# A change to a kernel

A Trainium2 kernel in raw Bass. Each change is traced through the code before it is run; then its result is given, and at the end why.

## The inputs

From the reference program:

~~~python
D_MODEL = 1024
BATCH = 1
SEQ = 256
DEPTH = 2
BLOCK = 128
MLA_HEADS = 8
MLA_NOPE = 64
MLA_ROPE = 32
MLA_V = 64
MLA_Q_RANK = 256
MLA_KV_RANK = 128
ROPE_BASE = 10000.0
CONV_CH = 256
CONV_GROUPS = 4
CONV_WIDTH = 31
SWA_HEADS = 4
SWA_KV_HEADS = 2
SWA_HEAD_DIM = 64
WINDOW = 128
MLA_OUT = MLA_HEADS * MLA_V
SWA_OUT = SWA_HEADS * SWA_HEAD_DIM
D_MIX = MLA_OUT + CONV_CH + SWA_OUT
IN_SPLITS = (MLA_Q_RANK, MLA_KV_RANK, MLA_ROPE, 2 * CONV_CH,
             SWA_HEADS * SWA_HEAD_DIM, SWA_KV_HEADS * SWA_HEAD_DIM, SWA_KV_HEADS * SWA_HEAD_DIM)
D_IN = 256 + 128 + 32 + 512 + 256 + 128 + 128
N_SUBKEYS = 128
N_EXPERTS = N_SUBKEYS * N_SUBKEYS
PEER_HEADS = 8
PEER_QDIM = 256
PEER_TOPK = 16
DN_ALPHA = (2 * DEPTH) ** 0.25
DN_BETA = (8 * DEPTH) ** -0.25
EPS = 1e-6
ADA_SCALE = 0.1
kernel_name = "hybrid_mla_conformer_swa_peer_deepnorm"
_drawn_inputs = setup_inputs
def setup_inputs(seed: int = 0) -> dict:
    key = jax.random.key(seed)
    ks = jax.random.split(key, 32)
    f32 = jnp.float32
    L, D = DEPTH, D_MODEL
    def nrm(k, shape, scale):
        return jax.random.normal(k, shape, f32) * scale
    def gain(k, shape):
        return 1.0 + 0.02 * jax.random.normal(k, shape, f32)
    return {
        "x": nrm(ks[0], (BATCH, SEQ, D), 1.0),
        "c": nrm(ks[1], (BATCH, D), 1.0),
        "w_ada": nrm(ks[2], (L, D, 6 * D), ADA_SCALE * D ** -0.5),
        "b_ada": nrm(ks[3], (L, 6 * D), 0.02),
        "w_in": nrm(ks[4], (L, D, D_IN), D ** -0.5),
        "g_q": gain(ks[5], (L, MLA_Q_RANK)),
        "w_uq": nrm(ks[6], (L, MLA_Q_RANK, MLA_HEADS * (MLA_NOPE + MLA_ROPE)), MLA_Q_RANK ** -0.5),
        "g_kv": gain(ks[7], (L, MLA_KV_RANK)),
        "w_ukv": nrm(ks[8], (L, MLA_KV_RANK, MLA_HEADS * (MLA_NOPE + MLA_V)), MLA_KV_RANK ** -0.5),
        "w_dw": nrm(ks[9], (L, CONV_WIDTH, CONV_CH), CONV_WIDTH ** -0.5),
        "b_dw": nrm(ks[10], (L, CONV_CH), 0.02),
        "g_conv": gain(ks[11], (L, CONV_CH)),
        "b_conv": nrm(ks[12], (L, CONV_CH), 0.02),
        "w_pw": nrm(ks[13], (L, CONV_CH, CONV_CH), CONV_CH ** -0.5),
        "b_pw": nrm(ks[14], (L, CONV_CH), 0.02),
        "sinks": nrm(ks[15], (L, SWA_HEADS), 1.0),
        "w_o": nrm(ks[16], (L, D_MIX, D), DN_BETA * D_MIX ** -0.5),
        "g_ln1": gain(ks[17], (L, D)),
        "b_ln1": nrm(ks[18], (L, D), 0.02),
        "w_pq": nrm(ks[19], (L, D, PEER_HEADS * PEER_QDIM), D ** -0.5),
        "sub_keys": nrm(ks[20], (L, PEER_HEADS, 2, N_SUBKEYS, PEER_QDIM // 2), (PEER_QDIM // 2) ** -0.5),
        "u_tab": nrm(ks[21], (L, N_EXPERTS, D), D ** -0.5),
        "v_tab": nrm(ks[22], (L, N_EXPERTS, D), DN_BETA),
        "g_ln2": gain(ks[23], (L, D)),
        "b_ln2": nrm(ks[24], (L, D), 0.02),
    }
def setup_inputs(seed=0):
    import zlib
    import numpy as np
    out = dict(_drawn_inputs(seed))
    spreads = {}
    factors = {'g_q': 4.278, 'g_kv': 3.329, 'g_conv': 2.699, 'b_conv': 3.123, 'sinks': 5.752}
    for name, (base, spread) in spreads.items():
        noise = np.random.default_rng([zlib.crc32(name.encode()), seed]).standard_normal(out[name].shape)
        drawn = base * np.exp(spread * noise) if base else spread * noise
        out[name] = __import__('jax').numpy.asarray(drawn.astype(out[name].dtype))
    for name, factor in factors.items():
        out[name] = (out[name] * factor).astype(out[name].dtype)
    return out
~~~

## The kernel

This version passes the check below. Parts that the changes do not touch are left out, as marked.

~~~python
import concourse.bass as bass
from concourse import mybir
from concourse.alu_op_type import AluOpType as ALU
from contextlib import ExitStack
F32 = mybir.dt.float32
U32 = mybir.dt.uint32
ACT = mybir.ActivationFunctionType
AX = mybir.AxisListType
P = 128
LAYERS = 2
D = 1024
SEQ = 256
TB = SEQ // P
KC = D // P
Q_RANK, KV_RANK, ROPE, CONV, TAPS = 256, 128, 32, 256, 31
MH, NOPE, MV = 8, 64, 64
# ... lines 17 to 25 left out
PH, PK, TOPK, NSUB = 8, 128, 16, 128
# ... lines 27 to 29 left out
MLA_SCALE = float(QK) ** -0.5
SWA_SCALE = float(SD) ** -0.5
LOWEST = -3.0e38
MASKED = -1.0e30
SH1, SC1, GT1, SH2, SC2, GT2 = range(6)
G_LN1, B_LN1, G_LN2, B_LN2 = range(4)
# ... lines 36 to 38 left out
RUNS = P // TOKS
QUAD = 32
PER_QUAD = QUAD // TOKS
# ... lines 42 to 47 left out
C_ONES = C_IOTA + NCAND
# ... lines 49 to 51 left out
C_PICKROW = C_COLUMN + PER_QUAD * QUAD
# ... lines 53 to 56 left out
UR = 6
VR = 8
# ... lines 59 to 61 left out
ADA_N = 512
ADA_CHUNKS = 6 * D // ADA_N
ADA_C = ADA_N // P
COLS_B = 6 * KC
WIN_SLOTS = 5
WO_SLOTS = 4
WO_ORDER = (0, 1, 2, 3, 6, 7, 4, 5)
DIAGS = 9
TAP_STEP = 3
TAP_SLOT = 31.2
CONV_STEPS = CC * TAPS
# ... lines 73 to 82 stand in the diff
def wpq_loads():
    held, user, loads = {}, {}, []
    for g in range(TURNS):
        what = (g // (PH * TB), head_of(g))
# ... lines 87 to 94 left out
    return sum(1 for load in wpq_loads() if load[2] % 2 == b and load[0] <= g)
def win_place(m, k):
# ... lines 97 to 101 left out
    return b, sum(buffer(i, j) == b for i in range(m + 1) for j in range(KC) if (i, j) <= (m, k))
def ada_slot(c):
# ... lines 104 to 114 stand in the diff
    return (m + 1) * PH * TOPK + (LAG - 1 if m < BLOCKS - 1 else -20)
def bank_uses():
    uses = []
    def use(fill, take, *names):
        uses.extend((fill, take, name) for name in names)
# ... lines 120 to 127 stand in the diff
        for fill, take, names in (
                (5, 6, "xa"), (6, 7, "xb"), (8, 23, "p0 p1 p2"), (24, 24.5, "ra rb" if l else ""), (25, 26, "sq sk"),
# ... lines 130 to 140 left out
    for fill, take, name in sorted(uses, key=lambda u: u[0]):
        bank = min(range(3), key=lambda b: until[b])
# ... lines 143 to 146 left out
def in_slot_order(*jobs):
    ahead = [[next(job), n, job] for n, job in enumerate(jobs)]
    def upto(slot):
        while ahead:
            first = min(ahead, key=lambda a: (a[0], a[1]))
            if first[0] > slot:
                break
            try:
                first[0] = next(first[2])
            except StopIteration:
                ahead.remove(first)
    return upto
class Chain:
    def __init__(self, eng, sem):
        self.eng, self.sem, self.n = eng, sem, 0
# ... lines 162 to 164 left out
    def sync(self):
        if self.n:
            self.eng.wait_ge(self.sem, self.n)
def build(nc, x, c, w_ada, b_ada, w_in, g_q, w_uq, g_kv, w_ukv, w_dw, b_dw, g_conv, b_conv, w_pw,
          b_pw, sinks, w_o, g_ln1, b_ln1, w_pq, sub_keys, u_tab, v_tab, g_ln2, b_ln2, consts, out):
    ctx = ExitStack()
    with ctx:
# ... lines 172 to 174 left out
        ring = sb("ring", [P, UR + VR, D])
# ... lines 176 to 179 left out
        wo = sb("wo", [P, WO_SLOTS * D])
# ... lines 181 to 188 left out
        rowbuf = sb("rowbuf", [P, ADA_N])
        cdiag = sb("cdiag", [P, DIAGS, P])
        modc = sb("modc", [P, LAYERS, COLS_B])
        colT = sb("colT", [P, LAYERS * (COLS_B + 4 * KC)])
        lift = sb("lift", [P, KC])
        ccol = sb("ccol", [P, KC])
# ... lines 195 to 232 left out
        place = sb("place", [P, 2, RUNS, QUAD])
# ... lines 234 to 237 left out
        ones = cst[:, C_ONES:C_ONES + P]
        pick_rows = cst[:, C_PICKROW:C_PICKROW + 1]
# ... lines 240 to 245 left out
        def view(t, lo, *shape):
            n = 1
            for d in shape:
                n *= d
            ap = t[:, lo:lo + n]
            if len(shape) == 2:
                return ap.rearrange("p (a b) -> p a b", a=shape[0])
            if len(shape) == 3:
                return ap.rearrange("p (a b c) -> p a b c", a=shape[0], b=shape[1])
            return ap
        def rows(ap, parts, shape):
            return ap[0:parts].rearrange("p (a b) -> p a b", a=shape)
        def over(ap, n):
# ... lines 259 to 265 stand in the diff
        wpw = view(small, 2560, CC, CONV)
        raw_b, raw_ln = skT[0:LAYERS * COLS_B, 0, :], skT[0:4 * LAYERS * KC, 1, :]
        pT = view(win, 0, AH, 2, P)
# ... lines 269 to 278 left out
        S = view(rows3, 0, AH, 2 * P)
# ... lines 280 to 284 left out
        eq = view(junk, 0, TOPK // 2, NCAND)
        ring_all = ring[:, :, :].rearrange("p s n -> p (s n)")
        half_n = KC // 2 * ADA_N
# ... lines 288 to 307 stand in the diff
            return modc[:, l, part * KC + k:part * KC + k + 1]
        def ln_cols(which, l):
            lo = LAYERS * COLS_B + (which * LAYERS + l) * KC
            return colT[:, lo:lo + KC]
# ... lines 312 to 316 left out
            return j // CC, j % CC
        XN_ORDER = [(1, 0), (1, 1), (2, 0), (1, 2), (2, 1), (1, 3), (2, 2), (2, 3)]
# ... lines 319 to 325 stand in the diff
        q_made q_out qT_made qT_out s_made s_out picks_ready gate_out idx_ready idx_spread idx_turned vidx_ready
# ... lines 327 to 330 left out
        def full(eng, name):
            b, n = place_of[name]
            eng.wait_ge(s[f"bank_full{b}"], n + 1)
            return SHARED[b]
        def added(eng, c, half):
            eng.wait_ge(s["sums_ready"], 2 * c + half + 1)
        def out_of(name):
            return s[f"bank_out{place_of[name][0]}"]
# ... lines 339 to 344 left out
        def small_load(eng, l):
            got = s[f"small_in{l}"]
            eng.dma_start(wuq, w_uq[l].rearrange("(k p) n -> p k n", p=P)).then_inc(got, 16)
            eng.dma_start(wukv, w_ukv[l]).then_inc(got, 16)
            eng.dma_start(wpw, w_pw[l].rearrange("(k p) n -> p k n", p=P)).then_inc(got, 16)
            eng.dma_start(wdraw[0:1, :], b_dw[l:l + 1, :]).then_inc(got, 16)
            eng.dma_start(wdraw[1:1 + TAPS, :], w_dw[l]).then_inc(got, 16)
            eng.dma_start(cols[:, 0:2], g_q[l].rearrange("(k p) -> p k", p=P), allow_slow_non_contiguous=True).then_inc(got, 16)
            eng.dma_start(cols[:, 2:3], g_kv[l].rearrange("(k p) -> p k", p=P), allow_slow_non_contiguous=True).then_inc(got, 16)
            for j, w in enumerate((g_conv, b_conv, b_pw)):
# ... lines 355 to 360 stand in the diff
                for half in halves or range(2):
                    to, _ = ada_place(l, c, half)
                    rows_ = slice(half * (D // 2), (half + 1) * (D // 2))
                    src = w_ada[l, rows_, c * ADA_N:(c + 1) * ADA_N].rearrange("(k p) n -> p k n", p=P)
                    sp.dma_start(ada_places[to], src).then_inc(s[f"ada_in{to}"], 16)
            def win_load(m, k):
                to, _ = win_place(m, k)
                sp.dma_start(win_w[to], w_in[m // TB, k * P:(k + 1) * P, :]).then_inc(s[f"win_in{to}"], 16)
            def wpq_load(l, hd):
# ... lines 370 to 385 stand in the diff
                sp.dma_start(cst[:, :], consts).then_inc(s["consts_in"], 16)
                sp.dma_start(ccol[:, :], c.rearrange("b (k p) -> p (b k)", p=P), allow_slow_non_contiguous=True).then_inc(s["c_in"], 16)
                for k in range(4):
                    ada_load(0, k)
                sp.dma_start(xs[:, :, :], x[0].rearrange("(t p) d -> p t d", p=P)).then_inc(s["x_in"], 16)
                for k in range(KC):
# ... lines 392 to 422 stand in the diff
                sp.dma_start(sk_raw, sub_keys[0].rearrange("h q n d -> n (h q) d")).then_inc(s["skr_in"], 16)
            def input_weights(m, slot, after):
                yield slot
# ... lines 426 to 428 left out
                for k in range(WIN_SLOTS, KC):
                    yield BASE[m] + 9 + 2 * (k - WIN_SLOTS)
                    sp.wait_ge(s["win_used"], 3 * m + k - WIN_SLOTS + 1)
# ... lines 432 to 456 stand in the diff
                    sp.dma_start(last_rows[:, j, :], w[1:2, :].to_broadcast([P, D])).then_inc(s["ln_in"], 16)
            def query_weights():
                for g, l, hd, last in wpq_loads():
                    if last is not None:
                        yield TOPK * (last - 3) + 13
                        sp.wait_ge(s["q_made"], last + 1)
                        wpq_load(l, hd)
            def stores():
                for t in range(TB):
# ... lines 466 to 478 stand in the diff
        def _(pool):
# ... lines 480 to 500 left out
            for j, w in enumerate((g_ln1, b_ln1, g_ln2, b_ln2)):
                n = LAYERS * KC
# ... lines 503 to 515 stand in the diff
        def _(act):
            copy = nc.scalar.copy
            f = nc.scalar.activation
            chain = Chain(act, s["act_chain"])
            def normalise(to, src, st):
                chain(f(st[:, 2:3], st[:, 0:1], ACT.Sqrt))
                chain.sync()
                chain(f(st[:, 3:4], st[:, 1:2], ACT.Copy, scale=st[:, 2:3]))
                chain.sync()
                return f(to, src, ACT.Identity, scale=st[:, 2:3], bias=st[:, 3:4])
# ... lines 526 to 535 stand in the diff
                if not last:
# ... lines 537 to 539 left out
                    copy(h[:, 512:D], Y[1][:, :]).then_inc(s["y_out"], 1)
                yield gate_slot(m) + 1
                for n in range(2):
                    bank = full(act, (f"l{n}", m))
                    copy(grow[:, n * 512:(n + 1) * 512], bank[:, :]).then_inc(out_of((f"l{n}", m)), 1)
# ... lines 545 to 547 left out
            def mixing(m, b):
                l, t = divmod(m, TB)
# ... lines 550 to 556 stand in the diff
                        e = f(hT[:, kk, cut], bank[:, k * P:(k + 1) * P], ACT.Identity,
                              scale=mcol(l, SC1, kk), bias=mcol(l, SH1, kk))
                    if l:
                        for k in range(4):
                            kk = 4 * half + k
                            e = f(rT[:, kk, :], bank[:, k * P:(k + 1) * P], ACT.Identity,
                                  scale=ln_col(G_LN2, l - 1, kk), bias=ln_col(B_LN2, l - 1, kk))
                    e.then_inc(out_of((name, m)), 1)
                yield b + 23
                bank = full(act, ("p0", m))
                copy(proj[:, 0:PROJ_N], bank[:, 0:PROJ_N]).then_inc(out_of(("p0", m)), 1)
# ... lines 568 to 650 left out
                copy(hT[:, 0:4, cut], rows(bank, P, 4)).then_inc(out_of(("ot0", m)), 1)
                bank = full(act, ("ot1", m))
                copy(hT[:, 6:8, cut], rows(bank[:, 0:2 * P], P, 2)).then_inc(out_of(("ot1", m)), 1)
                yield b + 58
                for n in range(2):
                    bank = full(act, (f"g{n}", m))
                    copy(grow[:, n * 512:(n + 1) * 512], bank[:, :]).then_inc(out_of((f"g{n}", m)), 1)
                if SK_SLOT.get(m) == 75:
                    yield from keys_out(m, b)
                yield b + 76.75
# ... lines 661 to 667 stand in the diff
                          scale=mcol(l, SC2, kk), bias=mcol(l, SH2, kk))
                e.then_inc(s["h2T_out"], 1)
                for kk in range(KC):
                    e = f(rT[:, kk, :], banks[kk // 4][:, kk % 4 * P:(kk % 4 + 1) * P], ACT.Identity,
                          scale=ln_col(G_LN1, l, kk), bias=ln_col(B_LN1, l, kk))
                    if kk % 4 == 3:
                        e.then_inc(out_of(("na" if kk < 4 else "nb", m)), 1)
# ... lines 675 to 740 left out
            f(ccol[:, :], ccol[:, :], ACT.Silu).then_inc(s["cs_ready"], 1)
            def first_columns():
                yield BASE[0] + 1
                act.wait_ge(s["cols_made"], 1)
# ... lines 745 to 751 stand in the diff
                for k in range(TOPK):
                    upto(i * TOPK + k)
# ... lines 754 to 766 left out
        def _(dve):
            v = nc.vector
            chain = Chain(dve, s["dve_chain"])
            def statistics(src, n, st, at, done):
# ... lines 771 to 777 left out
                chain(v.tensor_scalar(st[:, at - 1:at], st[:, at - 1:at], EPS, None, ALU.add))
                chain(v.tensor_scalar(st[:, at + 1:at + 2], st[:, at - 2:at - 1], -1.0, None, ALU.mult))
# ... lines 780 to 840 stand in the diff
                yield b + 1
# ... lines 842 to 960 left out
            def convolution(m, b):
                yield b + 52.8
                bank = full(dve, ("cv", m))
                statistics(bank[:, 0:CONV], CONV, cstat, 8, s["conv_stats"])
# ... lines 965 to 1045 left out
            def placements(g):
                dve.wait_ge(s["coef_turned"], g + 1)
                for q in range(P // QUAD):
                    lo = q * PER_QUAD
                    e = v.tensor_tensor(place[:, g % 2, lo:lo + PER_QUAD, :], column_mask,
# ... lines 1051 to 1057 stand in the diff
                for k in range(TOPK):
                    if 0 <= i + 1 < TURNS:
# ... lines 1060 to 1071 left out
        def _(pe):
# ... lines 1073 to 1075 left out
            def fill(name):
                b, n = place_of[name]
                assert made[b] == n, name
                made[b] += 1
                if n:
                    pe.wait_ge(s[f"bank_out{b}"], n)
                return SHARED[b]
            def filled(e, name):
                e.then_inc(s[f"bank_full{place_of[name][0]}"], 1)
# ... lines 1085 to 1091 left out
            def turned(names, src):
                for n, name in enumerate(names):
                    bank = fill(name)
# ... lines 1095 to 1133 stand in the diff
                cut = slice(t * P, (t + 1) * P)
                for half, name in enumerate(("xa", "xb")):
# ... lines 1136 to 1138 left out
                    else:
                        pe.wait_ge(s["xn_out"], xn_count(2, m - TB))
                    bank = fill((name, m))
                    for k in range(4):
                        kk = 4 * half + k
# ... lines 1144 to 1267 left out
                filled(e, ("ot0", m))
                bank = fill(("ot1", m))
                for n in range(2):
# ... lines 1271 to 1282 stand in the diff
                    if j == 4:
                        taken(pe, ("ot1", m))
                    if j == 6:
                        taken(pe, ("pw", m))
                    for n in range(2):
                        e = mm(banks[n][:, :], hT[:, k, cut], wo_w[slot][:, n * 512:(n + 1) * 512],
# ... lines 1289 to 1295 stand in the diff
                yield b + 77
                pe.wait_ge(s["xn_out"], xn_count(1, m))
                turned((("na", m), ("nb", m)), lambda kk: xs[:, t, kk * P:(kk + 1) * P])
# ... lines 1299 to 1304 left out
            def convolution(m, b):
                t = m % TB
                yield b + TAP_SLOT
                conv = fill(("cv", m))
                for j in range(CONV_STEPS):
                    if j and j % TAP_STEP == 0:
                        yield b + TAP_SLOT + j // TAP_STEP
                    k, n = conv_step(j)
                    q = CONV_STEPS * m + j
                    if j == 0:
                        taken(pe, ("glu", m))
                        mm(conv[:, 0:CONV], ones[0:1, :], wdraw[0:1, :], start=True, stop=False)
                    pe.wait_ge(s["diag_ready"], q + 1)
                    mm(conv[:, n * P:(n + 1) * P], hc[:, n, k:k + P], cdiag[:, q % DIAGS, :],
                       start=False, stop=False).then_inc(s["diag_used"], 1)
                filled(mm(conv[:, 0:CONV], zero_row, any_row[:, 0:CONV], start=False, stop=True), ("cv", m))
                yield b + 54.2
                taken(pe, ("cv", m))
                bank = fill(("cr", m))
                for n in range(CC):
                    e = tr(bank[:, n * P:(n + 1) * P], crow[:, n * P:(n + 1) * P], ident)
                filled(e, ("cr", m))
                yield b + 55.6
                taken(pe, ("cr", m))
                bank = fill(("pw", m))
                for n in range(CC):
                    for k in range(CC):
                        e = mm(bank[:, n * P:(n + 1) * P], wpw[:, k, n * P:(n + 1) * P], hnT[:, k, :],
                               start=k == 0, stop=k == CC - 1)
                filled(e, ("pw", m))
# ... lines 1335 to 1400 left out
            def weigh(g, ks):
                for k in ks:
                    n = g * TOPK + k
                    pe.wait_ge(v_in[n % VR], 16 * (n // VR + 1))
# ... lines 1405 to 1411 stand in the diff
                    for k in ks:
                        lo = QUAD * (run_of(k) // PER_QUAD)
                        e = mm(Y[n][lo:lo + QUAD, :], place[:, g % 2, run_of(k), :],
                               ring[:, UR + (g * TOPK + k) % VR, n * 512:(n + 1) * 512],
                               start=g % PH == 0 and k < P // QUAD, stop=g % PH == PH - 1 and k >= TOPK - P // QUAD,
                               tile_position=(0, lo))
                        if n == 1:
                            e.then_inc(s["v_used"], 1)
            def first_columns():
                yield BASE[0] + 0.9
                pe.wait_ge(s["rows_in"], 16 * 5)
                tr(Y[0][:, 0:LAYERS * COLS_B], raw_b, ident[0:LAYERS * COLS_B, 0:LAYERS * COLS_B])
                n = 4 * LAYERS * KC
                tr(Y[1][:, 0:n], raw_ln, ident[0:n, 0:n]).then_inc(s["cols_made"], 1)
# ... lines 1426 to 1456 left out
    half = ROPE // 2
# ... lines 1458 to 1491 left out
~~~

## The check

Each version is built for the chip and then run in the instruction-level simulator with its race detector on. The run must end, and the outputs must be finite and agree with the reference within bounds. A version can fail by a data race, a semaphore race, a deadlock, NaN or inf, wrong values, a read of memory that it has not written, or a refusal by the build. The simulator fills memory that was never written with NaN and refuses most reads of bytes that still belong to an earlier tile.

## Change 1, to the kernel above

~~~diff
--- before.py
+++ after.py
@@ -73,10 +73,12 @@
 TAP_SLOTS = -(-CONV_STEPS // TAP_STEP)
 BASE = (-140, 0, PH * TOPK + LAG, 2 * PH * TOPK + LAG)
 LAST_SLOT = TURNS * TOPK
-EARLY = 7
-ADA_SECOND = ((-91.8, 0.4, -85.75, -85.15), (-88.6, 0.35, -82.8, -81.8), (-85, 0.45, -79, -78), (-81, 0.9, -73, -72),
-              (-73.8, 0.9, -65.9, -65.1), (-64.5, 0.6, -59, -58), (-58, 1, -48, -47), (84, 0.7, 92, 95), (96, 0.7, 104, 107),
-              (108, 0.7, 116, 119), (214, 0.7, 222, 225), (226, 0.7, 234, 237))
+SUMS = 6
+ADDED = 7
+SUM_START = ((45.1, 0.18), (46.6, 0.18), (48.1, 0.55), (54.95, 0.4), (58.5, 1.0), (67, 1.6), (76, 0.3))
+SUM_USED = ((45.3, 46.2), (47, 47.6), (50.5, 52.5), (57.2, 60.5), (64, 68), (72, 75.3))
+COLUMN_SLOT = (53.36, 53.37, 57.6, 75.2, 75.3, 104.1, 104.2)
+SECOND_SLOT = {7: -35.5, 8: -35, 9: -26, 10: -15, 11: -8}
 def head_of(g):
     o = g % PH
     return o if g // PH % TB == 0 else PH - 1 - o
@@ -104,11 +106,9 @@
     if c < 4 or c >= 10:
         at = BASE[0] + c if c < 4 else (-12, 2)[c - 10]
         return at, at + 0.75, at + 1.25, at + 2
-    return tuple(BASE[0] + at for at in ((23.2, 23.9, 24.4, 24.9), (23.6, 25.5, 26.1, 26.6), (45.1, 45.4, 45.9, 46.4),
-                                         (45.5, 46.2, 47, 47.5), (46.5, 47.2, 47.6, 47.95),
-                                         (51.3, 52.05, 52.55, 53.3))[c - 4])
-def second_slot(c, n):
-    return ADA_SECOND[c][0] + ADA_SECOND[c][1] * n
+    return tuple(BASE[0] + at for at in ((23.2, 23.9, 24.4, 24.9), (23.6, 25.5, 26.1, 26.6), (35.4, 35.8, 38.2, 38.7),
+                                         (45.1, 45.4, 45.9, 46.4), (46.5, 47.2, 47.6, 47.95),
+                                         (53.32, 53.8, 54.25, 54.9))[c - 4])
 SK_SLOT = {0: 75, 2: 79}
 BACK_X = {0: 118, 1: 82, 2: 82, 3: 82}
 def gate_slot(m):
@@ -120,8 +120,7 @@
     for c in range(ADA_CHUNKS):
         made, copied, turned, kept = ada_slot(c)
         use(made, copied, ("ad", c))
-        use(turned, kept, ("as", 0, c))
-        use(*ADA_SECOND[c][2:], ("as", 1, c))
+        use(turned, kept, ("as", c))
     for m in range(BLOCKS):
         l, t = divmod(m, TB)
         sk = SK_SLOT.get(m)
@@ -259,7 +258,7 @@
             return ap.unsqueeze(1).to_broadcast([P, n, ap.shape[1]])
         def each(ap, n):
             return ap.unsqueeze(2).to_broadcast([P, ap.shape[1], n])
-        wo_w = [view(wo, j * D, D) for j in range(WO_SLOTS)]
+        wo_w = [view(wo, j * D, D) for j in range(WO_SLOTS)] + [ring[:, 8 + j, :] for j in range(WO_SLOTS)]
         wpq_w = [wpq[:, b, :].rearrange("p (k n) -> p k n", k=KC) for b in range(2)]
         wuq = view(small, 0, 2, MH * QK)
         wukv = view(small, 1536, MH * (NOPE + MV))
@@ -288,20 +287,28 @@
         win_w = [view(win, j * D_IN, D_IN) for j in range(WIN_SLOTS)] + [view(ring_all, 6 * half_n, D_IN)]
         ada_places = [view(ring_all, b * half_n, KC // 2, ADA_N) for b in range(6)] + \
             [view(wo, b * half_n, KC // 2, ADA_N) for b in range(2)]
+        def ada_pair(c):
+            return c % 2 if c < ADDED else 1 if c == ADDED + 1 else 2
         def ada_place(l, c, half):
-            if l and c >= EARLY:
-                return 6 + half, 4 + c - EARLY
-            if l == 0 and (c == 3 or c >= 10):
-                return 6 + half, max(1, c - 8)
-            n = 9 + c if l else c - (c > 3)
-            return n % 3 * 2 + half, n // 3 + 1
+            if l:
+                pair = ada_pair(c)
+                return pair * 2 + half, (2, 2, 4)[pair] + sum(ada_pair(i) == pair for i in range(c + 1))
+            if c in (3, 7) or c >= 10:
+                return 6 + half, (3, 7, 10, 11).index(c) + 1
+            return ((0, 1, 2, None, 0, 1, 2, None, 2, 2)[c] * 2 + half, (1, 1, 1, None, 2, 2, 2, None, 3, 4)[c])
+        def wo_slot(m, j):
+            return j if m == 0 else j % WO_SLOTS
         def sums_of(c):
-            return ring_all[:, 6 * half_n + c % 2 * ADA_N:6 * half_n + (c % 2 + 1) * ADA_N] if c < EARLY else rowbuf[:, :]
+            b = c % SUMS
+            if b < 4:
+                return ring_all[:, 6 * half_n + b * ADA_N:6 * half_n + (b + 1) * ADA_N]
+            return place[:, b - 4, :, :].rearrange("p a b -> p (a b)")
         def bank(name, n=512):
             return ctx.enter_context(nc.psum_tensor(name, [P, n], F32))
         Y = [bank("y0"), bank("y1")]
         HP = bank("hp", D)
         Q_BANK = bank("qb")
+        MOD_SUMS = Y[1][:, 4 * LAYERS * KC:4 * LAYERS * KC + COLS_B]
         SHARED = [bank(f"m{i}") for i in range(3)]
         place_of = bank_uses()
         def mcol(l, part, k):
@@ -319,7 +326,7 @@
         def xn_count(which, m):
             return XN_ORDER.index((which, m)) + 1
         names = """dve_chain act_chain consts_in c_in x_in cs_ready rows_in cols_made cols_out
-        ada_in0 ada_in1 ada_in2 ada_in3 ada_in4 ada_in5 ada_in6 ada_in7 cols_ready0 cols_ready1 sums_ready win_in0 win_in1 win_in2 win_in3 win_in4 win_in5 win_used small_in0 small_in1
+        ada_in0 ada_in1 ada_in2 ada_in3 ada_in4 ada_in5 ada_in6 ada_in7 cols_ready0 cols_ready1 sums_ready mod_full mod_rows mod_sums wo_in4 wo_in5 wo_in6 wo_in7 win_in0 win_in1 win_in2 win_in3 win_in4 win_in5 win_used small_in0 small_in1
         wo_in0 wo_in1 wo_in2 wo_in3 wo_used
         ln_in skr_in wpq_in0 wpq_in1 bank_full0 bank_full1 bank_full2 bank_out0 bank_out1 bank_out2 rms_sums rms_inverse rms_out
         glu_ready rope_ready max_ready exp_out diag_ready diag_used conv_stats crow_out ln_stats xn_out h2T_out h_made
@@ -355,6 +362,25 @@
                 eng.dma_start(cols[:, 3 + 2 * j:5 + 2 * j], w[l].rearrange("(k p) -> p k", p=P),
                              allow_slow_non_contiguous=True).then_inc(got, 16)
             eng.dma_start(sinkb[:, :], sinks[l:l + 1, :].to_broadcast([P, SH])).then_inc(got, 16)
+        def summed(eng, ops, chain, c, n):
+            to, by = sums_of(c), ccol[:, n:n + 1]
+            place_, held = ada_place(1, c, n // 4)
+            if n % 4 == 0:
+                eng.wait_ge(s[f"ada_in{place_}"], 16 * held)
+            if n == 0 and c >= SUMS:
+                eng.wait_ge(s["mod_sums"], c - SUMS + 1)
+            w = ada_places[place_][:, n % 4, :]
+            if n == 0:
+                chain(ops.tensor_scalar(to, w, by, None, ALU.mult))
+                return
+            chain.sync()
+            if n == 4:
+                added(eng, c, 0)
+            e = ops.scalar_tensor_tensor(to, w, by, to, ALU.mult, ALU.add)
+            if n % 4 < 3:
+                chain(e)
+            else:
+                e.then_inc(s["sums_ready"], 1)
         @block.sync
         def _(sp):
             def ada_load(l, c, *halves):
@@ -370,16 +396,26 @@
                 src = w_pq[l].rearrange("(k p) n -> p k n", p=P)[:, :, hd * 2 * PK:(hd + 1) * 2 * PK]
                 sp.dma_start(wpq_w[hd % 2], src).then_inc(s[f"wpq_in{hd % 2}"], 16)
             def wo_load(m, j):
-                sp.dma_start(wo_w[j % WO_SLOTS], w_o[m // TB, WO_ORDER[j] * P:(WO_ORDER[j] + 1) * P, :]
-                             ).then_inc(s[f"wo_in{j % WO_SLOTS}"], 16)
+                slot = wo_slot(m, j)
+                sp.dma_start(wo_w[slot], w_o[m // TB, WO_ORDER[j] * P:(WO_ORDER[j] + 1) * P, :]
+                             ).then_inc(s[f"wo_in{slot}"], 16)
+            def first_output_weights():
+                yield BASE[0] + 45.6
+                full(sp, ("ad", 7))
+                for j in range(WO_SLOTS):
+                    wo_load(0, j)
+                yield BASE[0] + 53.5
+                full(sp, ("ad", 9))
+                for j in range(WO_SLOTS, KC):
+                    wo_load(0, j)
             def output_weights(m, slot, after):
                 yield slot
-                after(sp)
+                full(sp, after)
                 for j in range(WO_SLOTS):
                     wo_load(m, j)
                 for j in range(WO_SLOTS, KC):
                     yield BASE[m] + 60 + 2 * (j - WO_SLOTS)
-                    sp.wait_ge(s["wo_used"], WO_SLOTS * m + j - WO_SLOTS + 1)
+                    sp.wait_ge(s["wo_used"], WO_SLOTS * (m - 1) + j - WO_SLOTS + 1)
                     wo_load(m, j)
             def startup():
                 yield BASE[0]
@@ -392,31 +428,41 @@
                     if k > WIN_SLOTS:
                         sp.wait_ge(s["win_used"], k - WIN_SLOTS)
                     win_load(0, k)
-                for k in range(4, 7):
+                for k in range(4, 8):
                     full(sp, ("ad", k - 4))
                     ada_load(0, k)
-                yield BASE[0] + 25
+                for k in range(2):
+                    yield ada_slot(k + 4)[0] + 0.5
+                    full(sp, ("ad", k + 4))
+                    ada_load(1, k)
+                for k in range(8, 10):
+                    yield ada_slot((6, 8)[k - 8])[0] + 0.5
+                    full(sp, ("ad", (6, 8)[k - 8]))
+                    ada_load(0, k)
                 for hd in range(2):
                     wpq_load(0, hd)
-                for k in range(7, 10):
-                    yield ada_slot(k - 3)[0] + 0.5
-                    full(sp, ("ad", k - 3))
-                    ada_load(0, k)
-                for k in range(3):
-                    yield ada_slot(k + 7)[0] + 0.5
-                    full(sp, ("ad", k + 7))
-                    ada_load(1, k)
-                for k in range(3, EARLY):
-                    for half in range(2):
-                        yield second_slot(k - 3, 4 * half + 3) + 0.1
-                        added(sp, k - 3, half)
-                        ada_load(1, k, half)
                 yield BASE[0] + 77
                 full(sp, ("w1", 0))
                 ada_load(0, 10)
                 yield ada_slot(10)[0] + 0.5
                 full(sp, ("ad", 10))
                 ada_load(0, 11)
+            def second_modulation():
+                for c in range(2, ADDED):
+                    for half in range(2):
+                        yield BASE[0] + SUM_USED[c - 2][half]
+                        added(sp, c - 2, half)
+                        ada_load(1, c, half)
+                yield BASE[0] + 74.5
+                full(sp, ("w1", 0))
+                ada_load(1, 7)
+                yield BASE[0] + 76.9
+                added(sp, 5, 1)
+                ada_load(1, 8)
+                for c, before in ((9, 7), (10, 9), (11, 10)):
+                    yield SECOND_SLOT[before] + 0.1
+                    sp.wait_ge(s["mod_full"], before - ADDED + 1)
+                    ada_load(1, c)
             def first_keys():
                 yield BASE[0] + 54.5
                 full(sp, ("o1", 0))
@@ -432,25 +478,11 @@
                     win_load(m, k)
             def second_layer():
                 yield 77
-                full(sp, ("w1", 1))
-                ada_load(1, EARLY)
                 taken(sp, ("w1", 1))
                 small_load(sp, 1)
-                for k in range(EARLY + 1, 10):
-                    for half in range(2):
-                        yield second_slot(k - 1, 4 * half + 3) + 0.1
-                        added(sp, k - 1, half)
-                        ada_load(1, k, half)
                 yield BASE[2] + 54.5
                 full(sp, ("o1", 2))
                 sp.dma_start(sk_raw, sub_keys[1].rearrange("h q n d -> n (h q) d")).then_inc(s["skr_in"], 16)
-                yield BASE[2] + 77
-                full(sp, ("w1", 2))
-                ada_load(1, 10)
-                for half in range(2):
-                    yield second_slot(10, 4 * half + 3) + 0.1
-                    added(sp, 10, half)
-                    ada_load(1, 11, half)
                 yield BASE[3] + 90
                 full(sp, ("pw", 3))
                 for j, w in enumerate((g_ln2, b_ln2)):
@@ -466,13 +498,13 @@
                     yield LAST_SLOT + LAG if t else (BLOCKS - 1) * P + LAG + 10
                     sp.wait_ge(s["out_ready"], t + 1)
                     sp.dma_start(out[0, t * P:(t + 1) * P, :], xs[:, t, :]).then_inc(s["out_stored"], 16)
-            upto = in_slot_order(startup(), output_weights(0, BASE[0] + 20, lambda e: full(e, ("ad", 3))), first_keys(),
+            upto = in_slot_order(startup(), first_output_weights(), second_modulation(), first_keys(),
                                  input_weights(1, -62, ("sk3", 0)), query_weights(),
-                                 output_weights(1, 30, lambda e: full(e, ("ad", 11))), second_layer(),
+                                 output_weights(1, 30, ("ad", 11)), second_layer(),
                                  input_weights(2, BASE[2] - 20, ("pw", 1)),
-                                 output_weights(2, BASE[2] + 33, lambda e: added(e, 9, 1)),
+                                 output_weights(2, BASE[2] + 30, ("w1", 1)),
                                  input_weights(3, BASE[3] - 20, ("sk3", 2)),
-                                 output_weights(3, BASE[3] + 30, lambda e: added(e, ADA_CHUNKS - 1, 1)), stores())
+                                 output_weights(3, BASE[3] + 30, ("w1", 2)), stores())
             upto(LAST_SLOT + LAG)
             sp.wait_ge(s["out_stored"], 16 * TB)
         @block.gpsimd
@@ -503,13 +535,13 @@
                 pool.dma_start(raw_ln[j * n:(j + 1) * n, :], w.rearrange("l (k p) -> (l k) p", p=P)
                                ).then_inc(s["rows_in"], 16)
             small_load(pool, 0)
-            full(pool, ("ad", 9))
-            added(pool, EARLY - 1, 1)
+            added(pool, ADDED - 1, 1)
+            pool.wait_ge(s["mod_full"], 2)
             for n in range(-TOPK, TURNS * TOPK + LAG):
                 if n + TOPK < TURNS * TOPK:
                     gather_u(*divmod(n + TOPK, TOPK))
                 if n == LAG:
-                    full(pool, ("as", 1, EARLY - 1))
+                    pool.wait_ge(s["mod_sums"], ADA_CHUNKS)
                 if n >= LAG:
                     gather_v(*divmod(n - LAG, TOPK))
         @block.scalar
@@ -526,10 +558,25 @@
             def modulation():
                 for k in range(ADA_CHUNKS):
                     yield ada_slot(k)[1]
-                    if k:
-                        full(act, ("as", 0, k - 1))
+                    if k == 10:
+                        act.wait_ge(s["mod_sums"], 11)
+                    elif k == 11:
+                        act.wait_ge(s["mod_sums"], ADA_CHUNKS)
+                    elif k:
+                        full(act, ("as", k - 1))
                     bank = full(act, ("ad", k))
                     copy(rowbuf[:, :], bank[:, :]).then_inc(out_of(("ad", k)), 1)
+            def second_rows():
+                for c in range(ADDED, ADA_CHUNKS):
+                    yield SECOND_SLOT[c] + 0.2
+                    act.wait_ge(s["mod_full"], c - ADDED + 1)
+                    if c == ADDED:
+                        full(act, ("as", 9))
+                    elif c == 11:
+                        full(act, ("as", 10))
+                    else:
+                        act.wait_ge(s["mod_sums"], c)
+                    copy(rowbuf[:, :], Y[0][:, :]).then_inc(s["mod_rows"], 1)
             def second_norm(m, b):
                 t = m % TB
                 last = m == BLOCKS - 1
@@ -550,7 +597,7 @@
                 cut = slice(t * P, (t + 1) * P)
                 for half, name in enumerate(("xa", "xb")):
                     yield b + 6 + half
-                    act.wait_ge(s[f"cols_ready{l}"], 1)
+                    act.wait_ge(s[f"cols_ready{l}"], 1 if l else 1)
                     bank = full(act, (name, m))
                     for k in range(4):
                         kk = 4 * half + k
@@ -661,7 +708,7 @@
                 act.wait_ge(s["ln_stats"], xn_count(1, m))
                 normalise(xs[:, t, :], xs[:, t, :], stat[:, 14:18]).then_inc(s["xn_out"], 1)
                 yield b + 78
-                act.wait_ge(s[f"cols_ready{l}"], 3)
+                act.wait_ge(s[f"cols_ready{l}"], 1 if l else 3)
                 banks = [full(act, ("na", m)), full(act, ("nb", m))]
                 for kk in range(KC):
                     e = f(hT[:, kk, cut], banks[kk // 4][:, kk % 4 * P:(kk % 4 + 1) * P], ACT.Identity,
@@ -745,7 +792,7 @@
                 nb, nl = LAYERS * COLS_B, 4 * LAYERS * KC
                 copy(colT[:, 0:nb], Y[0][:, 0:nb])
                 copy(colT[:, nb:nb + nl], Y[1][:, 0:nl]).then_inc(s["cols_out"], 1)
-            upto = in_slot_order(first_columns(), modulation(), mixing(0, BASE[0]), convolution(0, BASE[0]), mixing(1, BASE[1]), convolution(1, BASE[1]),
+            upto = in_slot_order(first_columns(), modulation(), second_rows(), mixing(0, BASE[0]), convolution(0, BASE[0]), mixing(1, BASE[1]), convolution(1, BASE[1]),
                                  second_norm(0, BASE[2]), mixing(2, BASE[2]), convolution(2, BASE[2]), second_norm(1, BASE[3]), mixing(3, BASE[3]), convolution(3, BASE[3]),
                                  second_norm(2, (BLOCKS - 1) * P + LAG), second_norm(3, LAST_SLOT + LAG))
             for i in range(-3, TURNS):
@@ -780,61 +827,45 @@
                 chain.sync()
                 v.reciprocal(st[:, at:at + 1], st[:, at - 1:at]).then_inc(done, 1)
             def second_sums():
-                for c in range(ADA_CHUNKS):
-                    to = sums_of(c)
+                for c in range(ADDED):
                     for n in range(KC):
-                        yield second_slot(c, n)
-                        place_, held = ada_place(1, c, n // 4)
-                        if n == 0:
-                            if c >= EARLY:
-                                full(dve, ("as", 1, c - 1))
-                                full(dve, ("as", 0, ADA_CHUNKS - 1))
-                            elif c >= 2:
-                                full(dve, ("as", 1, c - 2))
-                        if n % 4 == 0:
-                            dve.wait_ge(s[f"ada_in{place_}"], 16 * held)
-                        w = ada_places[place_][:, n % 4, :]
-                        by = ccol[:, n:n + 1]
-                        if n == 0:
-                            chain(v.tensor_scalar(to, w, by, None, ALU.mult))
-                            continue
-                        chain.sync()
-                        dve.wait_ge(s["sums_ready"], 2 * c + n // 4)
-                        e = v.scalar_tensor_tensor(to, w, by, to, ALU.mult, ALU.add)
-                        if n % 4 < 3:
-                            chain(e)
-                        else:
-                            e.then_inc(s["sums_ready"], 1)
-            def modulation(l):
-                def fold(scale, shift, gain, offset):
-                    scale = modc[:, l, scale * KC:(scale + 1) * KC]
-                    shift = modc[:, l, shift * KC:(shift + 1) * KC]
+                        yield BASE[0] + SUM_START[c][0] + SUM_START[c][1] * n
+                        summed(dve, v, chain, c, n)
+            def fold(l, scale, shift, weight, offset):
+                scale = modc[:, l, scale * KC:(scale + 1) * KC]
+                shift = modc[:, l, shift * KC:(shift + 1) * KC]
+                chain.sync()
+                chain(v.scalar_tensor_tensor(lift[:, :], scale, 1.0, offset, ALU.add, ALU.mult))
+                chain.sync()
+                chain(v.tensor_tensor(shift, shift, lift[:, :], ALU.add))
+                chain(v.scalar_tensor_tensor(scale, scale, 1.0, weight, ALU.add, ALU.mult))
+            def first_modulation():
+                for k in range(ADA_CHUNKS):
+                    yield ada_slot(k)[3]
+                    if k == 0:
+                        dve.wait_ge(s["cols_out"], 1)
+                    bank = full(dve, ("as", k))
+                    lo, hi = k * ADA_C, (k + 1) * ADA_C
+                    chain(v.tensor_tensor(modc[:, 0, lo:hi], bank[:, 0:ADA_C], colT[:, lo:hi], ALU.add))
                     chain.sync()
-                    chain(v.scalar_tensor_tensor(lift[:, :], scale, 1.0, offset, ALU.add, ALU.mult))
-                    chain.sync()
-                    chain(v.tensor_tensor(shift, shift, lift[:, :], ALU.add))
-                    chain(v.scalar_tensor_tensor(scale, scale, 1.0, gain, ALU.add, ALU.mult))
-                for k in range(ADA_CHUNKS):
-                    yield ADA_SECOND[k][3] if l else ada_slot(k)[3]
-                    if l == 0 and k == 0:
-                        dve.wait_ge(s["cols_out"], 1)
-                    bank = full(dve, ("as", l, k))
-                    lo, hi = k * ADA_C, (k + 1) * ADA_C
-                    chain(v.tensor_tensor(modc[:, l, lo:hi], bank[:, 0:ADA_C],
-                                          colT[:, l * COLS_B + lo:l * COLS_B + hi], ALU.add))
-                    chain.sync()
-                    dve.sem_inc(out_of(("as", l, k)), 1)
+                    dve.sem_inc(out_of(("as", k)), 1)
                     if k == 3:
-                        if l == 0:
-                            first = modc[:, 0, SC1 * KC:(SC1 + 1) * KC]
-                            chain(v.tensor_scalar(first, first, 1.0, None, ALU.add))
-                        else:
-                            fold(SC1, SH1, ln_cols(G_LN2, l - 1), ln_cols(B_LN2, l - 1))
+                        first = modc[:, 0, SC1 * KC:(SC1 + 1) * KC]
+                        chain(v.tensor_scalar(first, first, 1.0, None, ALU.add))
                     if k == 9:
-                        fold(SC2, SH2, ln_cols(G_LN1, l), ln_cols(B_LN1, l))
+                        fold(0, SC2, SH2, ln_cols(G_LN1, 0), ln_cols(B_LN1, 0))
                     if k in (3, 5, 9, 11):
                         chain.sync()
-                        dve.sem_inc(s[f"cols_ready{l}"], 1)
+                        dve.sem_inc(s["cols_ready0"], 1)
+            def later_modulation():
+                yield -3
+                dve.wait_ge(s["mod_sums"], ADA_CHUNKS)
+                chain(v.tensor_tensor(modc[:, 1, :], MOD_SUMS, colT[:, COLS_B:2 * COLS_B], ALU.add))
+                chain.sync()
+                fold(1, SC1, SH1, ln_cols(G_LN2, 0), ln_cols(B_LN2, 0))
+                fold(1, SC2, SH2, ln_cols(G_LN1, 1), ln_cols(B_LN1, 1))
+                chain.sync()
+                dve.sem_inc(s["cols_ready1"], 1)
             def second_norm(m, b):
                 l, t = divmod(m, TB)
                 xt, ht = xs[:, t, :], h[:, :]
@@ -1051,7 +1082,7 @@
                                         each(Q_BANK[:, Z_COEF + lo:Z_COEF + lo + PER_QUAD], QUAD), ALU.mult)
                 e.then_inc(s["place_ready"], 1)
             dve.wait_ge(s["consts_in"], 16)
-            upto = in_slot_order(modulation(0), mixing(0, BASE[0]), convolution(0, BASE[0]), mixing(1, BASE[1]), convolution(1, BASE[1]), modulation(1), second_sums(),
+            upto = in_slot_order(first_modulation(), second_sums(), mixing(0, BASE[0]), convolution(0, BASE[0]), later_modulation(), mixing(1, BASE[1]), convolution(1, BASE[1]),
                                  second_norm(0, BASE[2]), mixing(2, BASE[2]), convolution(2, BASE[2]), second_norm(1, BASE[3]), mixing(3, BASE[3]), convolution(3, BASE[3]),
                                  second_norm(2, (BLOCKS - 1) * P + LAG), second_norm(3, LAST_SLOT + LAG))
             for i in range(-2, TURNS):
@@ -1095,39 +1126,51 @@
                     for k in range(4):
                         e = tr(bank[:, k * P:(k + 1) * P], src(4 * n + k), ident)
                     filled(e, name)
+            def products_of(l, c, bank):
+                for k in range(KC):
+                    if k % 4 == 0:
+                        place_, held = ada_place(l, c, k // 4)
+                        pe.wait_ge(s[f"ada_in{place_}"], 16 * held)
+                    w = ada_places[place_][:, k % 4, :]
+                    q = k % 4 * QUAD
+                    e = mm(bank[q:q + QUAD, :], ccol[:, k:k + 1].to_broadcast([P, QUAD]), w,
+                           start=k < P // QUAD, stop=k >= KC - P // QUAD, tile_position=(0, q))
+                return e
             def modulation():
                 for k in range(ADA_CHUNKS):
                     yield ada_slot(k)[0]
-                    bank = fill(("ad", k))
-                    for kk in range(KC):
-                        if kk % 4 == 0:
-                            place_, held = ada_place(0, k, kk // 4)
-                            pe.wait_ge(s[f"ada_in{place_}"], 16 * held)
-                        w = ada_places[place_][:, kk % 4, :]
-                        q = kk % 4 * QUAD
-                        e = mm(bank[q:q + QUAD, :], ccol[:, kk:kk + 1].to_broadcast([P, QUAD]), w,
-                               start=kk < P // QUAD, stop=kk >= KC - P // QUAD, tile_position=(0, q))
-                    filled(e, ("ad", k))
+                    filled(products_of(0, k, fill(("ad", k))), ("ad", k))
             def modulation_columns():
                 for k in range(ADA_CHUNKS):
                     yield ada_slot(k)[2]
-                    bank = fill(("as", 0, k))
+                    bank = fill(("as", k))
                     taken(pe, ("ad", k))
                     for q in range(ADA_C):
                         e = mm(bank[:, q:q + 1], rowbuf[:, q * P:(q + 1) * P], pick_rows, start=True, stop=True)
-                    filled(e, ("as", 0, k))
+                    filled(e, ("as", k))
             def second_columns():
-                for k in range(ADA_CHUNKS):
-                    yield ADA_SECOND[k][2]
-                    bank = fill(("as", 1, k))
-                    added(pe, k, 1)
+                for c in range(ADA_CHUNKS):
+                    if c < ADDED:
+                        yield BASE[0] + COLUMN_SLOT[c]
+                        added(pe, c, 1)
+                    else:
+                        yield SECOND_SLOT[c]
+                        if c > ADDED:
+                            pe.wait_ge(s["mod_rows"], c - ADDED)
+                        products_of(1, c, Y[0]).then_inc(s["mod_full"], 1)
+                        yield SECOND_SLOT[c] + 0.3
+                        pe.wait_ge(s["mod_rows"], c - ADDED + 1)
+                    if c == 0:
+                        pe.wait_ge(s["cols_out"], 1)
+                    src, by = (sums_of(c), ones[:, 0:1]) if c < ADDED else (rowbuf, pick_rows)
                     for q in range(ADA_C):
-                        e = mm(bank[:, q:q + 1], sums_of(k)[:, q * P:(q + 1) * P], ones[:, 0:1], start=True, stop=True)
-                    filled(e, ("as", 1, k))
+                        e = mm(MOD_SUMS[:, c * ADA_C + q:c * ADA_C + q + 1], src[:, q * P:(q + 1) * P], by,
+                               start=True, stop=True)
+                    e.then_inc(s["mod_sums"], 1)
             def gate(m):
                 l = m // TB
                 yield gate_slot(m)
-                pe.wait_ge(s[f"cols_ready{l}"], 4)
+                pe.wait_ge(s[f"cols_ready{l}"], 1 if l else 4)
                 spread(l, GT2, (("l0", m), ("l1", m)))
             def mixing(m, b):
                 l, t = divmod(m, TB)
@@ -1271,12 +1314,12 @@
                     e = tr(bank[:, n * P:(n + 1) * P], h[:, (4 + n) * P:(5 + n) * P], ident)
                 filled(e, ("ot1", m))
                 yield b + 57
-                pe.wait_ge(s[f"cols_ready{l}"], 2)
+                pe.wait_ge(s[f"cols_ready{l}"], 1 if l else 2)
                 spread(l, GT1, (("g0", m), ("g1", m)))
                 for j, k in enumerate(WO_ORDER):
                     yield b + 59 + 2 * j
-                    slot = j % WO_SLOTS
-                    pe.wait_ge(s[f"wo_in{slot}"], 16 * (2 * m + j // WO_SLOTS + 1))
+                    slot = wo_slot(m, j)
+                    pe.wait_ge(s[f"wo_in{slot}"], 16 * (2 * m + j // WO_SLOTS if m else 1))
                     if j == 0:
                         taken(pe, ("ot0", m))
                         banks = [fill((f"w{n}", m)) for n in range(2)]
@@ -1289,7 +1332,7 @@
                                start=j == 0, stop=j == KC - 1)
                         if j == KC - 1:
                             filled(e, (f"w{n}", m))
-                    if j < KC - WO_SLOTS:
+                    if m and j < KC - WO_SLOTS:
                         e.then_inc(s["wo_used"], 1)
                 if SK_SLOT.get(m) == 75:
                     yield from keys(m, b)
@@ -1405,7 +1448,7 @@
                 if ks[0] == 0:
                     pe.wait_ge(s["place_ready"], g + 1)
                     if g == 0:
-                        pe.wait_ge(s["cols_out"], 1)
+                        pe.wait_ge(s["cols_ready1"], 1)
                     elif g % PH == 0:
                         pe.wait_ge(s["y_out"], g // PH)
                 for n in range(2):
~~~

### Trace

1. Hunks, in the diff's order.
   - Constants: `SUMS = 6`, `ADDED = 7`, and slot tables replacing `EARLY`/`ADA_SECOND`.
   - `ada_slot` times move. `bank_uses` drops the layer-1 column banks.
   - `wo_w` gains four entries, `ring[:, 8 + j, :]`. `ada_place`, `wo_slot` and `sums_of` change; sums may lie in `place`. `MOD_SUMS` is columns 64..111 of Y[1].
   - New semaphores `mod_full`, `mod_rows`, `mod_sums`, `wo_in4..7`.
   - `summed`; SP jobs reordered; the Pool waits before gathers change.
   - ACT: `rowbuf` waits and `second_rows`. DVE: seven chunks summed, one `later_modulation`. PE: `products_of`, `second_columns`.
   - Waits on `cols_ready1` become 1. The `wo_in` and `wo_used` counts change. `weigh` waits for `cols_ready1`.

2. Memory map. `half_n` = 4·512 = 2048 elements, two ring slots. Places 0..5 are ring slots 0-1, 2-3, 4-5, 6-7, 8-9, 10-11. `win_w[5]` and sums 0..3 start at 12288; sums end at 12288+2048 = 14336 = 14·1024, the end of the ring. `place[:, b - 4]` holds RUNS·QUAD elements, and the diff needs 512 of them: PER_QUAD·4 quadrants = RUNS and the run indexing of 16 picks fits RUNS = 16, so 512. The new wo slots 4..7 are exactly places 4 and 5.

3. Layer-0 load counts. Pair 0 takes c=0,4 (counts 1,2), pair 1 c=1,5 (1,2), pair 2 c=2,6,8,9 (1..4), and wo places c=3,7,10,11 (1..4). The SP waits are:
   - 4,5,6,7 after `full` of ad 0,1,2,3, the same places each time;
   - 8 after ad 6, and 9 after ad 8;
   - 10 after w1 of block 0, and 11 after ad 10.

   Every overwrite follows the product that read the place.

4. Layer-1 counts. Pair 0 takes c=0,2,4,6: 2+1..2+4 = 3..6. Pair 1 takes c=1,3,5,8: 3..6. Pair 2 takes c=7,9,10,11: 5..8. These match the number of loads. Load (1,0) follows ad 4 and (1,1) follows ad 5. Loads 2..6 follow `added(sp, c - 2, half)`, same pair and same half. Load 8 follows `added(sp, 5, 1)`. For 9,10,11 the wait is `before - ADDED + 1` = 1, 3, 4, the products of 7, 9, 10. No two loads of one semaphore are in flight together.

5. Does wo in ring slots 8..11 collide? `first_output_weights` waits for ad 7 before slots 0..3 (last held by c=7) and for ad 9 before slots 4..7 (last held by c=9). Load (1,7) into the same bytes waits for `full(sp, ("w1", 0))`, incremented by the last output product. PE matmuls complete in program order per the Trainium skill's TensorE page, so all eight are done.

6. wo counts. For m=0 each of eight semaphores gets one load, wait 16. For m=1, j=0: 16·(2+0) = 32, second load of slot 0; j=4: 48, third. m=3, j=7: 16·7 = 112, and loads of slot 3 are 1+2·3 = 7. `wo_used` now starts at m=1: wait 4(m-1)+j-3, increments 4 per block. m=2, j=4 waits for 5, right. Blocks 2 and 3 start after w1 of the previous block, block 1 after ad 11, which was the last reader of places 6 and 7.

7. `summed`. For c=0, n=0 writes, n=1..3 sync on the chain, and n=3 increments `sums_ready` to 1. n=4 waits `2*c + 1` = 1, so the unchained n=3 write is covered; n=5 syncs n=4's chain entry. c=6, n=0 reuses buffer 0 and waits `mod_sums` >= 1, which PE gives at slot 53.36 after reading sums 0. `sums_ready` is raised by DVE alone, in order. `ccol` after Silu: DVE has already waited for `as` banks whose inputs PE made from it.
   `sums_of(0)` overlays `win_w[5]`. DVE waits for `full(dve, ("as", 6))` at 38.7, and PE filled that bank at 38.2, after block 0's projections in PE order. That closes it.

8. Slot arithmetic for a deadlock. DVE c=2 starts at 48.1; its halves are requested at 45.3 and 46.2, waiting on DVE sums at 45.64 and 46.36. c=4's loads go at 50.5 and 52.5, c=5's at 57.2 and 60.5, c=6's at 64 and 68. All are before their readers, at 58.5, 67 and 76. c=5 ends at 78.2 while c=6 says 76; a late yield runs next in the same generator, so the order is kept. SP stalls at 76.9 for c=5, whose own loads are long issued. Load 9 goes at 47.0, before its product at 53.32. No printed cycle.

9. Y[1]. `first_columns` writes columns 0..63, ACT copies them, and `cols_out` follows. PE waits `cols_out` at c=0, so no PE write meets ACT in that bank. Do 48 products with `start=True` damage one another? The Trainium skill's PSUM page says the flag clears bits, not data, and each column is one complete product; nothing accumulates, so all 48 values stay. DVE reads after `mod_sums` >= 12, and `weigh(0)` waits `cols_ready1`, which follows that read.

10. Y[0]. PE c=7 fills it after `cols_out`. c=8 waits `mod_rows` >= 1, c=11 waits 4, so each ACT read precedes the overwrite. ACT waits `mod_full` c-6: 1..5, one per product. `weigh(0)` is behind `mod_sums` 12, which is behind `mod_rows` 5.

11. `rowbuf` order on ACT: k=0..9, c=7 (-35.3), 8, 9, 10 (-14.8), k=10 (-11.25), c=11 (-7.8), k=11 (2.75). Waits: c=7 on as 9; c=8,9,10 on `mod_sums` 8,9,10; k=10 on 11; c=11 on as 10; k=11 on 12. Each names the previous reader exactly. PE reads c=10 at -14.7, before ACT needs it.

12. Gathers. U slots 0..5 cover pair 0 and place 2. `added(pool, 6, 1)` ends pair 0, and `mod_full` >= 2 ends c=8 in pair 1. V slots 6..13 cover place 3, pair 2 and the ring sums; `mod_sums` >= 12 at n == LAG ends them. `place` is first rewritten by DVE in turn 0, after its own `mod_sums` wait at -3.

13. `later_modulation`. One add takes a single PSUM input, [P,48], with a colT slice of 48 columns. `fold` syncs first, before the second op, and again at the next fold, which also protects `lift`. G_LN2 of layer 0 and G_LN1 of layer 1 are the same columns as before. `cols_ready1` is raised once and every printed wait asks 1. `cols_ready0` rises at 3, 5, 9, 11, matching waits 1, 2, 3, 4.

14. Shared banks. The new `as`/`ad` times pass through `bank_uses` and `fill`'s assert; the allocation loop and some block entries are left out, so the fit cannot be recomputed. Semaphores grow by seven. SBUF does not grow.

15. Weighing. No printed line yields a fault. The riskiest new access is the output weights laid in ring slots 8..11 and then overwritten by load (1,7); `full(sp, ("w1", 0))` closes it. The residual doubt is the shared-bank fit under the moved slots. The forecast is that this version passes.

Verdict before the run: it passes the check (chance of passing: 82 in 100).

### Result

The version passed the check. It also gave the right result on a Trainium2 chip.

## Why change 1 passed

A near version failed with a data race:

~~~text
RaceCondition: Single-core race (core 0)
WRITE(ring) without proper synchronization with prior op READ(ring) which is DVE instruction #108, but this WRITE is only synchronized with DVE instructions through #107. The current op is SDMA packets on HWDGE queue of SP (qSPDynamicHW) engines 0,1,2,3,4,5,6,7,8,9,10,11,12,13,14,15 (#58 on engine 0).
[cut]
~~~

From that version to this one:

~~~diff
--- before.py
+++ after.py
@@ -289,5 +289,5 @@
             [view(wo, b * half_n, KC // 2, ADA_N) for b in range(2)]
         def ada_pair(c):
-            return c % 2 if c < ADDED or c == ADDED + 1 else 2
+            return c % 2 if c < ADDED else 1 if c == ADDED + 1 else 2
         def ada_place(l, c, half):
             if l:
@@ -560,5 +560,5 @@
                     yield ada_slot(k)[1]
                     if k == 10:
-                        act.wait_ge(s["mod_sums"], 10)
+                        act.wait_ge(s["mod_sums"], 11)
                     elif k == 11:
                         act.wait_ge(s["mod_sums"], ADA_CHUNKS)
@@ -573,5 +573,5 @@
                     if c == ADDED:
                         full(act, ("as", 9))
-                    elif c == 10:
+                    elif c == 11:
                         full(act, ("as", 10))
                     else:
~~~

The easiest break is the reuse of the ring space that holds the layer-1 weight chunks. In `second_modulation`, SP loads chunk 8 after `added(sp, 5, 1)`, that is `sums_ready` >= 12. This covers DVE's reads of chunk 5 and nothing of chunk 6. The load is safe only if chunk 8 lands where chunk 5 lay. `return c % 2 if c < ADDED else 1 if c == ADDED + 1 else 2` does that: chunks 1, 3, 5 and 8 share pair 1, ring slots 4 to 7, with counts 3 to 6.

The near version had `c == ADDED + 1` in the `c % 2` branch, so chunk 8 fell in pair 0, ring slots 0 to 3, which chunk 6 held. The wait was the same. The message fits: an SP DMA writes `ring` over a read by DVE instruction #108, while the write is ordered only through #107. Likely #107 ends chunk 5 and #108 is the first read of chunk 6; the message names neither chunk. The other two hunks change waits on ACT before copies into `rowbuf` and have no part in this race on `ring`. They mend a separate fault that the message does not report: the near version's copy for c=10, at slot -14.8, waited for `full(act, ("as", 10))`, and that bank is filled only after ACT's own later copy of `("ad", 10)` at -11.25. Step 11 checked the mended order.

The deciding rule comes from the code and the message: the semaphore value waited for must cover the last reader of the bytes overwritten.

The trace in hindsight. The forecast was right. Step 4 decided it: it placed chunks 1, 3, 5 and 8 in pair 1 with counts 3 to 6, and tied load 8 to `added(sp, 5, 1)`, the last reader there. Step 15 named another access as the riskiest, the output weights in ring slots 8 to 11; its closing line holds, but the near version broke at the reuse in step 4. Steps 7 and 14 rested partly on left-out lines: the projections, and the allocation loop with some of its entries. The pass settles the shared-bank fit under the moved slots, and the chip run gave the right result too.

To carry over. When a chunk is assigned to another buffer of a ring, find the chunk that last held that buffer and check that the semaphore value the loading DMA waits for covers its last read, not the last read of a neighbouring chunk.
